# A change to a kernel

A Trainium2 kernel in raw Bass. Each change is traced through the code before it is run; then its result is given, and at the end why.

## The inputs

From the reference program:

~~~python
D_MODEL = 1024
BATCH = 1
SEQ = 256
DEPTH = 2
GRID_W = 64
CTX_LEN = 256
N_MIXERS = 2
N_A_LAYERS = (DEPTH + 1) // 2
N_B_LAYERS = DEPTH // 2
D_FF = 2816
N_MOD = 9
EPS = 1e-6
ROPE_BASE = 10000.0
Q_BLOCK = 128
NEG_INF = -1e30
A_HEADS = 8
A_HEAD_DIM = 64
A_V_DIM = 2 * A_HEAD_DIM
A_QKV_COLS = 3 * A_HEADS * A_V_DIM
A_WIDTH = A_HEADS * A_V_DIM
B_Q_HEADS = 16
B_KV_HEADS = 4
B_HEAD_DIM = 64
B_GROUP = B_Q_HEADS // B_KV_HEADS
B_QKV_COLS = (B_Q_HEADS + 2 * B_KV_HEADS) * B_HEAD_DIM
B_WIDTH = B_Q_HEADS * B_HEAD_DIM
WINDOW = 128
BAND_BLOCK = 128
DEPTH_2 = 1
N_HEADS_DIL = 6
N_HEADS_MOBA = 6
N_HEADS_MEM = 4
N_HEADS_MIX = N_HEADS_DIL + N_HEADS_MOBA + N_HEADS_MEM
HEAD_DIM = D_MODEL // N_HEADS_MIX
W_DIL = N_HEADS_DIL * HEAD_DIM
W_MOBA = N_HEADS_MOBA * HEAD_DIM
W_MEM = N_HEADS_MEM * HEAD_DIM
MIX_WIDTH = W_DIL + W_MOBA + W_MEM
IN_WIDTH = 3 * W_DIL + 3 * W_MOBA + W_MEM
DIL_CONFIGS = ((128, 1), (512, 4), (2048, 16))
MOBA_BLOCK = 256
MOBA_TOPK = 3
def setup_inputs(seed=0):
    out = dict(first_inputs(seed))
    for name, value in second_inputs(seed + 1).items():
        if name != "x":
            out[name + "_2"] = value
    return out
def setup_inputs(seed=0):
    import zlib
    import numpy as np
    out = dict(_drawn_inputs(seed))
    spreads = {}
    factors = {'a_q_gain': 2.822,
     'a_k_gain': 2.705,
     'b_q_gain': 7.103,
     'b_k_gain': 7.031,
     'b_sink': 8.0,
     'qg_dil_2': 5.651,
     'kg_dil_2': 5.344,
     'qg_moba_2': 5.583,
     'kg_moba_2': 5.316,
     'qg_mem_2': 4.609,
     'kg_mem_2': 4.853,
     'g_memtok_2': 3.481,
     'og_dil_2': 15.614,
     'og_moba_2': 15.169,
     'og_mem_2': 20.372,
     'g_ffn_2': 11.875}
    for name, (base, spread) in spreads.items():
        noise = np.random.default_rng([zlib.crc32(name.encode()), seed]).standard_normal(out[name].shape)
        drawn = base * np.exp(spread * noise) if base else spread * noise
        out[name] = jnp.asarray(drawn.astype(out[name].dtype))
    for name, factor in factors.items():
        out[name] = (out[name] * factor).astype(out[name].dtype)
    return out
~~~

## The kernel

This version passes the check below. Parts that the changes do not touch are left out, as marked.

~~~python
from contextlib import ExitStack
import concourse.bass as bass
from concourse import mybir
F32 = mybir.dt.float32
F32R = mybir.dt.float32r
F16 = mybir.dt.float16
U32 = mybir.dt.uint32
ACT = mybir.ActivationFunctionType
ALU = mybir.AluOpType
AX_X = mybir.AxisListType.X
P = 128
D = 1024
KC = D // P
NT = 256
# ... lines 15 to 28 left out
ADA_PART = (14, 12, 10)
# ... lines 30 to 40 left out
TOKENS_PER_GROUP = 4
ROUTE_CHUNKS = 44
EXP_CHUNKS = 32
SPREAD_GROUPS = 256 // TOKENS_PER_GROUP
EARLY_CHUNKS = ROUTE_CHUNKS + SPREAD_GROUPS
GATE_SCALE = 2.0 ** 15
# ... lines 47 to 88 left out
    return first, at
RING, N_RING = ring_plan()
ADA_FROM, ADA_TO = RING["pair_a"], RING["pair_a"] + ADA_TILES * len(HOSTED["pair_a"])
def is_ada(t):
    return ADA_FROM <= t < ADA_TO
def split_at(t):
    return t - max(0, min(t, ADA_TO) - ADA_FROM)
def ada_source(g):
    part = 0 if g < ADA_PART[0] else 1 if g < ADA_PART[0] + ADA_PART[1] else 2
    return FIRST[f"ada{part}"] + ADA_TILES * (g - sum(ADA_PART[:part]))
def program(nc, w_stream, x_in, mem_in, small_in, const_in, rope_in, fan_in, mask_in, bias_in, sub_in, gelu_dram, out):
    with ExitStack() as ctx:
        def sb(name, shape, at, dt=F32):
            return nc.alloc_sbuf_tensor_at(name, shape, dt, offset=at)
        def sem(name):
            return ctx.enter_context(nc.semaphore(name))
        KB = 1024
        base = 1152
        raw = sb("raw", [P, R, D], base)
        w_hi = sb("w_hi", [P, R, D], base + 16 * KB, F32R)
        w_lo = sb("w_lo", [P, R, D], base + 32 * KB, F32R)
        X = sb("X", [P, HALVES, KC, NT], base + 48 * KB)
        H = sb("H", [P, HALVES, 2, KC, NT], base + 64 * KB, F32R)
        x_squares = sb("x_squares", [P, KC, 2 * NT], base + 64 * KB)
        gates_at = base + 80 * KB
        arena = base + 96 * KB
        scratch = arena + 88 * KB
        act_hi = sb("act_hi", [P, FC, 2 * NT], arena, F32R)
        act_lo = sb("act_lo", [P, FC, 2 * NT], arena + 44 * KB, F32R)
        Q = sb("Q", [P, KC, 2 * NT], arena)
        K = sb("K", [P, KC, 2 * NT], arena + 16 * KB)
        V = sb("V", [P, 4, D], arena + 32 * KB)
        Qc = sb("Qc", [P, KC, NT], arena)
        Kc = sb("Kc", [P, KC, NT], arena + 8 * KB)
        Vc = sb("Vc", [P, 2, D], arena + 16 * KB)
        bias = sb("bias", [P, 12, 2, NT], arena + 24 * KB)
        pT = sb("pT", [P, 2, 2 * D], arena + 48 * KB)
        probs = sb("probs", [P, 3, 2, 512], arena + 64 * KB)
        logits_b = sb("logits_b", [P, 2, 2, 512], arena + 24 * KB)
        logits_c = sb("logits_c", [P, 2, 2, NT], arena + 76 * KB)
        rope = sb("rope", [P, 2, 512], arena + 80 * KB)
        mask = sb("mask", [P, 2, 512], arena + 84 * KB)
        sub = sb("sub", [P, PEER_ROWS, P], arena)
        S = sb("S", [P, 2, PEER_ROWS, P], arena + 8 * KB)
        cand = sb("cand", [P, 2, 8, 256], arena + 24 * KB)
        match = sb("match", [P, 8, TOPK, TOPK], arena + 40 * KB)
        top_v = sb("top_v", [P, 2, PEER_ROWS, TOPK], arena + 48 * KB)
        top_i = sb("top_i", [P, 2, PEER_ROWS, TOPK], arena + 50 * KB, U32)
        top_f = sb("top_f", [P, 2, PEER_ROWS, TOPK], arena + 52 * KB)
        best_v = sb("best_v", [P, 2, 8, TOPK], arena + 54 * KB)
        best_i = sb("best_i", [P, 2, 8, TOPK], arena + 55 * KB, U32)
        half_i = sb("half_i", [P, 2, 2, P], arena + 56 * KB, U32)
        half_f = sb("half_f", [P, 2, 2, P], arena + 58 * KB)
        sel = sb("sel", [P, 2, 2, P], arena + 60 * KB)
        gate_tok = sb("gate_tok", [P, 2, P], arena + 62 * KB)
        gate_sum = sb("gate_sum", [P, 2, 2, 8], arena + 63 * KB)
        stage_raw = sb("stage_raw", [P, 2, 512], scratch)
        stage_sq = sb("stage_sq", [P, 2, 512], scratch + 4 * KB)
        stage_rs = sb("stage_rs", [P, 2, 512], scratch + 8 * KB)
        stage_y = sb("stage_y", [P, 2, 512], scratch + 12 * KB)
        ada_rows = sb("ada_rows", [P, 512], scratch + 12 * KB)
        ada_start = sb("ada_start", [P, ADA_TILES * len(ADA_ORDER), D], arena)
        start_rows = sb("start_rows", [P, START_BATCHES, 512], arena + 64 * KB)
        ada_side = sb("ada_side", [P, 2, D], scratch + 4 * KB)
        part = sb("part", [P, 2, 512], scratch + 16 * KB)
        mem_squares = sb("mem_squares", [P, KC, NT], arena + 80 * KB)
        mem_rs = sb("mem_rs", [P, NT], arena + 87 * KB)
        stage_z = sb("stage_z", [P, 2, 512], scratch + 16 * KB)
        consts = sb("consts", [P, 4, P], scratch + 20 * KB)
        ident, ones, ones_head, rot = (consts[:, n, :] for n in range(4))
        small = sb("small", [P, N_SMALL], scratch + 22 * KB)
        mod = sb("mod", [P, 2, ADA_CHUNKS, 2], scratch + 24 * KB + 64)
        tiny = sb("tiny", [P, 64], scratch + 25 * KB + 192)
        turn_sign = tiny[:, 48:49]
        strip_sum = sb("strip_sum", [P, C_AT + 2], scratch + 22 * KB + 2016)
        cs = sb("cs", [P, KC, C_AT + STRIP], scratch + 25 * KB + 448)
        mem = sb("mem", [P, KC, NT], scratch + 27 * KB + 128)
        dens = sb("dens", [P, KC, 4, 2], scratch + 35 * KB + 128)
        o_sums = sb("o_sums", [P, KC, 4], scratch + 35 * KB + 384)
        o_root = sb("o_root", [P, KC, 4], scratch + 35 * KB + 512)
        row_pick = sb("row_pick", [P, 2 * BATCH_MAX - 1 + STRIP], scratch + 35 * KB + 640)
        G = sb("G", [P, P, NT], gates_at)
        peer_at = gates_at + 128 * KB
        idx_T = sb("idx_T", [P, 3, NT], peer_at)
        iota = sb("iota", [P, P], peer_at + 3 * KB)
        spread1 = sb("spread1", [P, 2, TOKENS_PER_GROUP, 2, P], peer_at + 4 * KB, F16)
# ... lines 175 to 181 stand in the diff
        pw_hi = sb("pw_hi", [P, 2, NT], peer_at + 4 * KB, F32R)
        pw_lo = sb("pw_lo", [P, 2, NT], peer_at + 6 * KB, F32R)
        zeros = sb("zeros", [P, 512], peer_at + 12 * KB)
        ident_kept = sb("ident_kept", [P, P], peer_at + 14 * KB)
        sums_tok = sb("sums_tok", [P, 2, D], base)
        bank = [ctx.enter_context(nc.psum_tensor(f"bank{n}", [P, 512], F32)) for n in range(8)]
        in_loaded = sem("in_loaded")
        x_loaded = sem("x_loaded")
        rows_ready = sem("rows_ready")
        turned = sem("turned")
        mod_stored = sem("mod_stored")
        cs_ready = sem("cs_ready")
        mod_ready = sem("mod_ready")
        mem_split = sem("mem_split")
        raw_loaded = [sem(f"raw_loaded{s}") for s in range(R)]
        hi_ready = sem("hi_ready")
        lo_ready = sem("lo_ready")
        tile_used = sem("tile_used")
        x_done = sem("x_done")
        sq_ready = sem("sq_ready")
        x_squared = sem("x_squared")
        x_added = sem("x_added")
        x_summed = sem("x_summed")
        sq_used = sem("sq_used")
        x_sq_ready = sem("x_sq_ready")
        x_sums_ready = sem("x_sums_ready")
        acc_ready = sem("acc_ready")
        half_done = sem("half_done")
        mem_sums = sem("mem_sums")
        mem_sq = sem("mem_sq")
        mem_loaded = sem("mem_loaded")
        ada_in = [sem(f"ada_in{n}") for n in range(len(ADA_ORDER))]
        side_loaded = [sem(f"side_loaded{n}") for n in range(2)]
        side_added = sem("side_added")
        part_summed = sem("part_summed")
        ada_done = sem("ada_done")
        rs_ready = sem("rs_ready")
        mem_root = sem("mem_root")
        z_ready = sem("z_ready")
        y_ready = sem("y_ready")
        hh_ready = sem("hh_ready")
        hl_ready = sem("hl_ready")
        silu_done = sem("silu_done")
        a_ready = sem("a_ready")
        act_hi_ready = sem("act_hi_ready")
        act_lo_ready = sem("act_lo_ready")
        dve_chain = sem("dve_chain")
        act_chain = sem("act_chain")
        table_loaded = sem("table_loaded")
        const_made = sem("const_made")
        lam_ready = sem("lam_ready")
        out_stored = sem("out_stored")
        gelu_stored = [sem(f"gelu_stored{q}") for q in range(R)]
        gelu_loaded = [sem(f"gelu_loaded{q}") for q in range(R)]
        stage_sems = {}
        def of(stage, name):
            key = f"{stage}_{name}"
            if key not in stage_sems:
                stage_sems[key] = sem(key)
            return stage_sems[key]
        def sm(name, c=0, n=1):
            at = SMALL[name][0] + c
            return small[:, at:at + n]
        def h_ap(kind, c, halves):
            return H[:, :, kind, c, :] if halves == "LC" else H[:, "LC".index(halves), kind, c, :]
        def cols(buf, halves):
            return buf.rearrange("p (a n) -> p a n", a=2) if halves == "LC" else buf[:, 0:NT]
        def width(halves):
            return NT * len(halves)
        def mod_col(layer, which, c, half):
            return mod[:, layer, which * KC + c, half:half + 1]
        def x_src(halves):
            return lambda c: X[:, :, c, :] if halves == "LC" else X[:, 0, c, :]
        def modulated(layer, shift, scale):
            return (lambda c, half: mod_col(layer, scale, c, half)), (lambda c, half: mod_col(layer, shift, c, half))
        def gain(name, per_chunk=True):
            return (lambda c, half: sm(name, c if per_chunk else 0)), None
        whole = [(list(range(KC)), D)]
        NORMS = {}
        chunk_at = summed_at = own_at = shifted_at = group_at = 0
# ... lines 262 to 421 left out
        def _(sp):
# ... lines 423 to 427 left out
            def fetch(to, n):
                return sp.dma_start(to, w_stream[bass.ds(n, 1)].rearrange("o p n -> p (o n)"))
# ... lines 430 to 499 left out
        def _(act):
            chain = [0]
            def link(ins):
                chain[0] += 1
                ins.then_inc(act_chain, 1)
                act.wait_ge(act_chain, chain[0])
# ... lines 506 to 526 left out
            def root_of(to, src, bias):
                link(nc.scalar.activation(to, src, ACT.Ln, bias=bias))
# ... lines 529 to 618 left out
            def ffn(f, halves, update):
# ... lines 620 to 625 left out
                link(nc.scalar.activation(tiny[:, 8:9], tiny[:, 0:1], ACT.Silu))
                def chunks(i, side, done):
# ... lines 628 to 639 left out
                    if f == 0 and isinstance(i, int) and i == 0:
# ... lines 641 to 643 left out
                        link(nc.scalar.activation(tiny[:, 8:9], tiny[:, 0:1], ACT.Silu))
# ... lines 645 to 690 left out
            def attend_a():
# ... lines 692 to 719 left out
                def root(n, heads):
                    act.wait_ge(of("pair_a", "var_ready"), n + 1)
                    part = o_root[:, heads[0]:heads[-1] + 1, :]
                    root_of(part, part, tiny[:, 1:2]).then_inc(of("pair_a", "root_ready"), 1)
# ... lines 724 to 875 left out
            def gelu_table():
                link(nc.scalar.activation(tiny_gelu, zeros[:, 0:1], ACT.Gelu))
# ... lines 878 to 882 left out
            def gelu_out(i, q, first=False, at=0):
# ... lines 884 to 889 left out
                act.dma_start(gelu_dram[bass.ds(c, 1)].rearrange("o p n -> p (o n)"), gelu[:, q, :]
# ... lines 891 to 902 left out
            for n in range(3):
                act.wait_ge(of("peer", "idx_tr"), n + 1)
                nc.scalar.activation(idx_T[:, n, :], bank[n][:, 0:NT], ACT.Copy).then_inc(of("peer", "idx_ready"), 1)
            def gates_out(k, b, tok):
                act.wait_ge(of("peer", "spread"), k + 1)
                nc.scalar.activation(G[:, :, bass.ds(tok, TOKENS_PER_GROUP)],
                                     bank[b][:, :].rearrange("p (q e) -> p e q", q=TOKENS_PER_GROUP), ACT.Copy,
                                     scale=1.0 / GATE_SCALE).then_inc(of("peer", "gates"), 1)
            def spread_step(i, q, first=False):
                k = R * i + q
                early(i, q, at=ROUTE_CHUNKS)
                if not (first and q == 0):
                    gates_out(k - 1, (q - 1) % R, TOKENS_PER_GROUP * (k - 1))
# ... lines 916 to 923 left out
            def load_gelu(i, q):
                act.dma_start(gelu_in[:, q, :], gelu_dram[bass.ds(R * i + q, 1)].rearrange("o p n -> p (o n)")
# ... lines 926 to 929 left out
            for k in (SPREAD_GROUPS - 2, SPREAD_GROUPS - 1):
                gates_out(k, k % R, TOKENS_PER_GROUP * k)
# ... lines 932 to 976 left out
        def _(dve):
            chain = [0]
            def link(ins):
                chain[0] += 1
                ins.then_inc(dve_chain, 1)
                dve.wait_ge(dve_chain, chain[0])
            def split(t, i=0, per=0):
# ... lines 984 to 989 left out
                nc.vector.tensor_tensor(w_lo[:, s, :], raw[:, s, :], w_hi[:, s, :].bitcast(F32), ALU.subtract
                                        ).then_inc(lo_ready, 1)
            def batch_store(host):
# ... lines 993 to 997 left out
                nc.vector.tensor_tensor(to, src, added[:, :, :, None].to_broadcast([P, n, 4, 2]), ALU.add
                                        ).then_inc(mod_stored, 1)
            def start_store(b):
# ... lines 1001 to 1003 left out
                for n in range(2):
                    g = ADA_ORDER[2 * b + n]
                    ins = nc.vector.tensor_tensor(to[:, g, :, :], src[:, n, :, :],
                                                  added[:, g, :][:, :, None].to_broadcast([P, 4, 2]), ALU.add)
                ins.then_inc(mod_stored, 1)
            def norm(name, after={}):
# ... lines 1010 to 1012 left out
                def low(c):
# ... lines 1014 to 1018 left out
                    nc.vector.tensor_tensor(h_ap(1, c, hv), cols(y, hv), h_ap(0, c, hv).bitcast(F32), ALU.subtract
                                            ).then_inc(hl_ready, 1)
                for g, (chunks, _) in enumerate(n["groups"]):
                    rs = stage_rs[:, g % 2, :]
                    dve.wait_ge(rs_ready, n["group_at"] + g + 1)
                    for c in chunks:
                        if c >= 4:
                            dve.wait_ge(hl_ready, n["chunk_at"] + c - 3)
                        if n["shift"] is None:
                            ins = nc.vector.scalar_tensor_tensor(out=cols(z_buf(c), hv), in0=n["src"](c),
                                                                 scalar=n["scale"](c, 0), in1=cols(rs, hv),
                                                                 op0=ALU.mult, op1=ALU.mult)
                        else:
                            ins = nc.vector.tensor_tensor(cols(z_buf(c), hv), n["src"](c), cols(rs, hv), ALU.mult)
# ... lines 1033 to 1039 left out
            def norm_by_halves(name, split_next, rest_of_update):
# ... lines 1041 to 1043 left out
                def z(step):
# ... lines 1045 to 1047 left out
                    nc.vector.tensor_tensor(z_buf(c)[:, half_cols("LC"[half])], X[:, half, c, :], stage_rs[:, half, 0:NT],
                                            ALU.mult).then_inc(z_ready, 1)
                def low(step):
# ... lines 1051 to 1053 left out
                    nc.vector.tensor_tensor(H[:, half, 1, c, :], stage_y[:, c % 2, half_cols("LC"[half])],
                                            H[:, half, 0, c, :].bitcast(F32), ALU.subtract).then_inc(hl_ready, 1)
# ... lines 1056 to 1076 left out
            def update(m, half, src, gate):
                return nc.vector.scalar_tensor_tensor(out=X[:, half, m, :], in0=src, scalar=gate, in1=X[:, half, m, :],
                                                      op0=ALU.mult, op1=ALU.add)
# ... lines 1080 to 1084 left out
            def late_rows(stage, u, half, gate, per):
                for m in range(KC - late(u), KC):
# ... lines 1087 to 1090 left out
                    update(m, "LC".index(half), late_bank(u, m, half)[:, half_cols(half)],
                           gate(m, "LC".index(half))).then_inc(x_done, 1)
            def rows_out(stage, u, gate, per):
                halves, n = UPDATES[u]
                for m in range(KC):
# ... lines 1096 to 1099 left out
                    if m < KC - n:
                        dve.wait_ge(tile_used, RING[stage] + per * (m + 1))
                        for half in range(len(halves)):
                            ins = update(m, half, bank[4 + m % 4][:, half * NT:(half + 1) * NT], gate(m, half))
                        ins.then_inc(x_done, 1)
                if n:
                    late_rows(stage, u, "L", gate, per)
            def ffn(f, layer, which, halves, up):
                w = width(halves)
                t0, t1 = RING[f"wi{f}"], RING[f"wo{f}"]
                def side_tile(j, n):
                    before = groups_before(f)
                    dve.wait_ge(side_loaded[n % 2], 16 * (2 * before + n // 2 + 1) + 32 * j)
                    for k in range(2):
                        for v in range(2):
                            add = 4 * n + 2 * k + v
                            src, scale = ada_side[:, n % 2, k * 512:(k + 1) * 512], cs[:, 2 * n + k, C_AT + v:C_AT + v + 1]
                            if add >= 2:
                                dve.wait_ge(side_added, SIDE_ADDS * before + add - 1 + SIDE_ADDS * j)
                                ins = nc.vector.scalar_tensor_tensor(out=part[:, v, :], in0=src, scalar=scale,
                                                                     in1=part[:, v, :], op0=ALU.mult, op1=ALU.add)
                            else:
                                if not (isinstance(j, int) and before + j == 0):
                                    dve.wait_ge(part_summed, before + j)
                                ins = nc.vector.tensor_scalar(part[:, v, :], src, scale, None, ALU.mult)
                            ins.then_inc(side_added, 1)
                def chunks(i, side, done):
                    for jj in range(2):
# ... lines 1128 to 1135 left out
                        nc.vector.tensor_tensor(stage_y[:, jj, 0:w], stage_raw[:, jj, 0:w], bank[2 * jj + 1][:, 0:w],
                                                ALU.mult).then_inc(a_ready, 1)
# ... lines 1138 to 1140 left out
                        nc.vector.tensor_tensor(act_lo[:, 2 * i + jj, 0:w], stage_y[:, jj, 0:w],
                                                act_hi[:, 2 * i + jj, 0:w].bitcast(F32), ALU.subtract
# ... lines 1143 to 1145 left out
                    if f == 0 and isinstance(i, int) and i == 0:
                        dve.wait_ge(mem_root, 1)
                        link(nc.vector.reciprocal(mem_rs[:, :], mem_rs[:, :]))
                        for c in range(KC):
                            ins = nc.vector.scalar_tensor_tensor(out=mem[:, c, :], in0=mem[:, c, :],
                                                                 scalar=sm("g_mem", c), in1=mem_rs[:, :],
                                                                 op0=ALU.mult, op1=ALU.mult)
# ... lines 1153 to 1169 left out
            def project(stage, early=None):
# ... lines 1171 to 1178 left out
                def scaled(k):
# ... lines 1180 to 1186 left out
                    nc.vector.scalar_tensor_tensor(out=to, in0=stage_raw[:, k % 2, 0:w], scalar=sm(t["gain"]), in1=rs,
                                                   op0=ALU.mult, op1=ALU.mult).then_inc(of(stage, "y_ready"), 1)
                def second(k):
# ... lines 1190 to 1203 left out
                    else:
# ... lines 1205 to 1207 left out
                        link(nc.vector.stream_shuffle(stage_z[:, 0, 0:w], stage_y[:, y % 2, 0:w], HALF_TURN))
                        link(nc.vector.tensor_tensor(stage_z[:, 0, 0:w], stage_z[:, 0, 0:w], rope[:, 1, 0:w], ALU.mult))
                        dve.wait_ge(of(stage, "cos_ready"), y)
                        if t["to"] == "K2":
                            link(nc.vector.tensor_tensor(stage_z[:, 0, 0:w], stage_z[:, 0, 0:w], stage_z[:, 1, 0:w],
# ... lines 1213 to 1256 left out
            def signed_rope(loaded):
                dve.wait_ge(table_loaded, loaded)
                link(nc.vector.tensor_scalar(rope[:, 1, :], rope[:, 1, :], turn_sign, None, ALU.mult))
            def attend_a():
# ... lines 1261 to 1271 left out
                def weigh(u):
# ... lines 1273 to 1277 left out
                    link(nc.vector.reciprocal(ratio, dens[:, p, q, 1:2]))
                    link(nc.vector.scalar_tensor_tensor(out=ratio, in0=ratio, scalar=tiny[:, 6:7], in1=dens[:, p, q, 0:1],
                                                        op0=ALU.mult, op1=ALU.mult))
                    nc.vector.scalar_tensor_tensor(out=probs[:, r, 0, 0:hi - lo], in0=probs[:, r, 1, 0:hi - lo], scalar=ratio,
                                                   in1=probs[:, r, 0, 0:hi - lo], op0=ALU.mult, op1=ALU.add
# ... lines 1283 to 1287 left out
                def variance(heads):
                    part = slice(heads[0], heads[-1] + 1)
                    dve.wait_ge(of("pair_a", "o_summed"), heads[-1] + 1)
                    link(nc.vector.tensor_tensor(o_root[:, part, :], dens[:, part, :, 0], dens[:, part, :, 0], ALU.mult))
                    nc.vector.scalar_tensor_tensor(out=o_root[:, part, :], in0=o_root[:, part, :], scalar=EPS,
                                                   in1=o_sums[:, part, :], op0=ALU.mult, op1=ALU.add
# ... lines 1294 to 1296 left out
                def scaled(c):
                    dve.wait_ge(of("pair_a", "o_ready"), c + 1)
                    o = Q[:, c, :].rearrange("p (q e) -> p q e", q=4)
                    nc.vector.tensor_tensor(o, o, o_root[:, c, :][:, :, None].to_broadcast([P, 4, P]), ALU.mult
                                            ).then_inc(of("pair_a", "o_scaled"), 1)
                def low(c):
                    dve.wait_ge(of("pair_a", "oh_ready"), c + 1)
                    nc.vector.scalar_tensor_tensor(out=h_ap(1, c, "LC"), in0=cols(head_bank(c), "LC"), scalar=sm("a_sub"),
                                                   in1=h_ap(0, c, "LC").bitcast(F32), op0=ALU.mult, op1=ALU.subtract
                                                   ).then_inc(of("pair_a", "ol_ready"), 1)
                dve.wait_ge(lam_ready, 2)
                link(nc.vector.tensor_tensor(tiny[:, 6:7], tiny[:, 5:6], tiny[:, 4:5], ALU.subtract))
                link(nc.vector.tensor_scalar(tiny[:, 6:7], tiny[:, 6:7], -LAM_INIT, None, ALU.add))
# ... lines 1310 to 1342 left out
            def attention(pair):
                plan = PAIRS[pair]
                units, per = plan["units"], plan["per"]
                def maxima(u):
# ... lines 1347 to 1366 left out
                    link(ins)
                    if pair == "pair_b":
                        nc.vector.tensor_tensor(tiny[:, 28 + 2 * b:30 + 2 * b], sm("sink", 2 * p, 2), top, ALU.subtract)
                    nc.vector.tensor_scalar(tiny[:, 16 + 2 * b:18 + 2 * b], top, -1.0, None,
                                            ALU.mult).then_inc(of(pair, "max_ready"), 1)
                def weigh(u):
# ... lines 1373 to 1378 left out
                    if pair == "pair_b":
                        link(nc.vector.tensor_tensor(den, den, tiny[:, 36 + 2 * r:38 + 2 * r], ALU.add))
                    link(nc.vector.reciprocal(den, den))
                    for c in range(2):
                        ins = nc.vector.tensor_scalar(probs[:, r, c, 0:n], probs[:, r, c, 0:n], den[:, c:c + 1],
                                                      None, ALU.mult)
                    ins.then_inc(of(pair, "w_ready"), 1)
                def low(p):
                    dve.wait_ge(of(pair, "o_ready"), p + 1)
                    nc.vector.tensor_tensor(H[:, 0, 1, p, :], value_bank(pair, p)[:, 0:NT], H[:, 0, 0, p, :].bitcast(F32),
                                            ALU.subtract).then_inc(of(pair, "ol_ready"), 1)
# ... lines 1390 to 1400 left out
            def project_out(stage, gate, halves, up):
                rows_out(stage, up, lambda m, half: sm("one") if gate is None else mod_col(gate, 5, m, half), 1)
            nc.vector.memset(zeros[:, :], 0.0)
            nc.vector.memset(cs[:, :, :], 0.0)
            link(nc.vector.memset(row_pick[:, :], 0.0))
            nc.vector.memset(row_pick[:, 2 * BATCH_MAX - 1:2 * BATCH_MAX], 1.0)
            link(nc.vector.memset(tiny[:, :], 0.0))
# ... lines 1408 to 1411 left out
            for n in range(2):
                ins = nc.vector.tensor_tensor_reduce(stage_z[:, n, 0:HEAD], lam[:, 2 * n, :], lam[:, 2 * n + 1, :],
                                                     1.0, 0.0, ALU.mult, ALU.add, tiny[:, 2 + n:3 + n])
            ins.then_inc(lam_ready, 1)
            nc.vector.tensor_scalar(sm("a_q"), sm("a_q"), SCALE, None, ALU.mult)
            link(nc.vector.tensor_scalar(sm("a_sub"), sm("a_sub"), 1.0 - LAM_INIT, None, ALU.mult))
            nc.vector.tensor_reduce(strip_sum[:, :], ident.rearrange("p (n w) -> p w n", w=STRIP)[:, 0:C_AT + 2, :], AX_X,
                                    ALU.add).then_inc(cs_ready, 1)
            def adjust(layer, ones_more, halved, chunks=range(KC)):
                for which in ones_more:
                    part = mod[:, layer, which * KC + chunks[0]:which * KC + chunks[-1] + 1, :]
                    ins = nc.vector.tensor_scalar(part, part, 1.0, None, ALU.add)
                for which in halved:
                    part = mod[:, layer, which * KC:(which + 1) * KC, :]
                    ins = nc.vector.tensor_scalar(part, part, 0.5, None, ALU.mult)
                return ins
            def first_norm():
                n = NORMS["pre0"]
                rs = stage_rs[:, 0, :]
                def z(c):
                    if c >= 4:
                        dve.wait_ge(hl_ready, c - 3)
                    nc.vector.tensor_tensor(cols(z_buf(c), "LC"), X[:, :, c, :], cols(rs, "LC"), ALU.mult).then_inc(z_ready, 1)
                def shifted(c):
                    for half in range(HALVES):
                        ins = nc.vector.tensor_scalar(stage_y[:, c % 2, half * NT:(half + 1) * NT],
                                                      z_buf(c)[:, half * NT:(half + 1) * NT], n["scale"](c, half),
                                                      n["shift"](c, half), ALU.mult, ALU.add)
                    ins.then_inc(y_ready, 1)
                def low(c):
                    dve.wait_ge(y_ready, c + 1)
                    dve.wait_ge(hh_ready, c + 1)
                    nc.vector.tensor_tensor(h_ap(1, c, "LC"), cols(stage_y[:, c % 2, :], "LC"), h_ap(0, c, "LC").bitcast(F32),
                                            ALU.subtract).then_inc(hl_ready, 1)
# ... lines 1446 to 1480 left out
            link(nc.vector.tensor_reduce(turn_sign, rot, AX_X, ALU.add, negate=True))
# ... lines 1482 to 1503 left out
            nc.vector.tensor_tensor(H[:, 1, 1, :, :], mem[:, :, :], H[:, 1, 0, :, :].bitcast(F32), ALU.subtract
# ... lines 1505 to 1509 left out
            steps()
            dve.wait_ge(of("pair_c", "o_ready"), KC)
            norm("og_c")
            project_out("out_c", None, "L", 6)
            norm("ffn_c")
            project("peer_q")
            def best16(rows):
                def each(op):
                    for row in rows:
                        ins = op(*row)
                    link(ins)
                each(lambda s, v, ix: nc.vector.max(v[:, 0:8], s))
                each(lambda s, v, ix: nc.vector.max_index(ix[:, 0:8], v[:, 0:8], s))
                each(lambda s, v, ix: nc.vector.match_replace(s, v[:, 0:8], s, -3.0e38))
                each(lambda s, v, ix: nc.vector.max(v[:, 8:16], s))
                each(lambda s, v, ix: nc.vector.max_index(ix[:, 8:16], v[:, 8:16], s))
            own_lows = [n for n in range(ROUTE_CHUNKS) if not any(n in steps for steps in POOL_LOWS)]
            def route_low(n):
                t = RING["peer"] + AHEAD + n
                if n == 0 or n - 1 not in own_lows:
                    dve.wait_ge(lo_ready, split_at(t))
                split(t)
            dve.wait_ge(of("peer_q", "z_ready"), PEER_ROWS)
            best16([(S[:, t, r, :], top_v[:, t, r, :], top_i[:, t, r, :]) for t in range(2) for r in range(PEER_ROWS)])
            link(nc.vector.tensor_copy(top_f[:, :, :, :], top_i[:, :, :, :]))
            for t in range(2):
                pair = top_v[:, t, :, :].rearrange("p (h a) k -> p h a k", a=2)
                for h in range(8):
                    ins = nc.vector.tensor_tensor(
                        cand[:, t, h, :].rearrange("p (a b) -> p a b", a=TOPK),
                        pair[:, h, 0, :][:, :, None].to_broadcast([P, TOPK, TOPK]),
                        pair[:, h, 1, :][:, None, :].to_broadcast([P, TOPK, TOPK]), ALU.add)
                    if h % 4 == 3:
                        route_low(own_lows[2 * t + h // 4])
            link(ins)
            best16([(cand[:, t, h, :], best_v[:, t, h, :], best_i[:, t, h, :]) for t in range(2) for h in range(8)])
            for t in range(2):
                flat_i = best_i[:, t, :, :].rearrange("p h k -> p (h k)")
                nc.vector.tensor_scalar(half_i[:, t, 0, :], flat_i, 4, None, ALU.logical_shift_right)
                ins = nc.vector.tensor_scalar(half_i[:, t, 1, :], flat_i, 15, None, ALU.bitwise_and)
            link(ins)
            link(nc.vector.tensor_copy(half_f[:, :, :, :], half_i[:, :, :, :]))
            for t in range(2):
                ins = nc.vector.tensor_tensor(gate_tok[:, t, :].rearrange("p (h k) -> p h k", k=TOPK),
                                              best_v[:, t, :, :], best_v[:, t, :, 0:1].to_broadcast([P, 8, TOPK]),
                                              ALU.subtract)
            link(ins)
            nc.vector.tensor_copy(best_v[:, :, :, :].rearrange("p t h k -> p t (h k)"), gate_tok[:, :, :]
                                  ).then_inc(of("peer", "top_ready"), 1)
            count = iota[:, 0:TOPK]
            dve.wait_ge(of("peer", "iota_ready"), 1)
            for t in range(2):
                for a in range(2):
                    for n in own_lows[4 + 4 * (2 * t + a):][:2]:
                        route_low(n)
                    link(nc.vector.tensor_tensor(
                        match[:, :, :, :],
                        half_f[:, t, a, :].rearrange("p (h k) -> p h k", k=TOPK)[:, :, :, None].to_broadcast(
                            [P, 8, TOPK, TOPK]),
                        count[:, None, None, :].to_broadcast([P, 8, TOPK, TOPK]), ALU.is_equal))
                    keys = top_f[:, t, :, :].rearrange("p (h a) j -> p h a j", a=2)[:, :, a, :]
                    link(nc.vector.tensor_tensor(match[:, :, :, :], match[:, :, :, :],
                                                 keys[:, :, None, :].to_broadcast([P, 8, TOPK, TOPK]), ALU.mult))
                    for n in own_lows[4 + 4 * (2 * t + a) + 2:][:2]:
                        route_low(n)
                    ins = nc.vector.tensor_reduce(sel[:, a, t, :].rearrange("p (h k) -> p h k", k=TOPK),
                                                  match[:, :, :, :], AX_X, ALU.add)
                    link(ins)
            for n in own_lows[20:]:
                route_low(n)
            dve.wait_ge(of("peer", "exp_ready"), 1)
            for t in range(2):
                ins = nc.vector.tensor_reduce(gate_sum[:, 0, t, :], best_v[:, t, :, :], AX_X, ALU.add)
            link(ins)
            link(nc.vector.reciprocal(gate_sum[:, 1, :, :], gate_sum[:, 0, :, :]))
            for t in range(2):
                ins = nc.vector.tensor_tensor(gate_tok[:, t, :].rearrange("p (h k) -> p h k", k=TOPK),
                                              best_v[:, t, :, :],
                                              gate_sum[:, 1, t, :][:, :, None].to_broadcast([P, 8, TOPK]), ALU.mult)
            ins.then_inc(of("peer", "routed"), 1)
# ... lines 1590 to 1598 stand in the diff
                if not (first and q < 2):
                    dve.wait_ge(of("peer", "spread"), k - 1)
                tok = TOKENS_PER_GROUP * k
# ... lines 1602 to 1611 stand in the diff
                onehots(0, q, True)
            with dve.Fori(1, SPREAD_GROUPS // R) as i:
                for q in range(R):
                    onehots(i, q, False)
            t0 = RING["peer"]
            t1, t2 = t0 + EARLY_CHUNKS, t0 + 2 * EARLY_CHUNKS
            def weight(c, b, src):
                nc.vector.tensor_tensor(pw[:, b, :], src, G[:, c, :], ALU.mult).then_inc(of("peer", "w_ready"), 1)
            def weight_low(c, b):
                dve.wait_ge(of("peer", "w_hi"), c + 1)
                nc.vector.tensor_tensor(pw_lo[:, b, :], pw[:, b, :], pw_hi[:, b, :].bitcast(F32), ALU.subtract
                                        ).then_inc(of("peer", "w_lo"), 1)
            def early_weight(i, q):
                dve.wait_ge(gelu_loaded[q], 16 * i + 16)
                weight(R * i + q, q % 2, gelu_in[:, q, :])
            dve.wait_ge(of("peer", "gates"), NT // TOKENS_PER_GROUP)
            early_weight(0, 0)
            weight_low(0, 0)
            early_weight(0, 1)
            def early_v(i, last):
                for q in range(R):
                    if not (last and q + 1 >= R):
                        weight_low(R * i + q + 1, (q + 1) % 2)
                    if not (last and q + 2 >= R):
                        early_weight(i + (q + 2) // R, (q + 2) % R)
                    split(t1 + q + AHEAD, i, R)
            with dve.Fori(0, EARLY_CHUNKS // R - 1) as i:
                early_v(i, False)
            early_v(EARLY_CHUNKS // R - 1, True)
            def late_weight(c, b):
                dve.wait_ge(of("peer", "gelu"), c + 1)
                weight(c, b, gelu[:, b, :])
                weight_low(c, b)
            for b in range(2):
                split(t2 + b + AHEAD)
                late_weight(EARLY_CHUNKS + b, b)
            def two_chunks(i):
                for b in range(2):
                    t = t2 + 2 + 2 * b
                    split(t + AHEAD, i, 4)
                    split(t + 1 + AHEAD, i, 4)
                    late_weight(EARLY_CHUNKS + 2 * i + 2 + b, b)
            with dve.Fori(0, (EXPERT_CHUNKS - EARLY_CHUNKS) // 2 - 2) as i:
                two_chunks(i)
            two_chunks((EXPERT_CHUNKS - EARLY_CHUNKS) // 2 - 2)
            dve.wait_ge(tile_used, N_RING)
            for dh in range(2):
                nc.vector.tensor_copy(sums_tok[:, 1, dh * 512:(dh + 1) * 512], bank[2 + dh][:, :]
                                      ).then_inc(of("peer", "dve_tok"), 1)
            for c in range(KC):
                dve.wait_ge(of("peer", "out_turned"), c - c % 2 + 2)
                nc.vector.tensor_tensor(X[:, 0, c, :], X[:, 0, c, :],
                                        bank[4 + c // 2][:, (c % 2) * NT:(c % 2 + 1) * NT], ALU.add).then_inc(of("peer", "out_ready"), 1)
        @block.gpsimd
        def _(pool):
            def norm_by_halves(name):
                n = NORMS[name]
                for step in range(2 * KC):
                    half, c = step // KC, step % KC
                    cut = half_cols("LC"[half])
                    pool.wait_ge(z_ready, n["chunk_at"] + step + 1)
                    if step >= 2:
                        pool.wait_ge(hl_ready, n["chunk_at"] + step - 1)
                    nc.gpsimd.tensor_scalar(stage_y[:, c % 2, cut], z_buf(c)[:, cut], n["scale"](c, half),
                                            n["shift"](c, half), ALU.mult, ALU.add).then_inc(y_ready, 1)
            def norm(name):
                n = NORMS[name]
                for c in range(KC):
                    pool.wait_ge(z_ready, n["chunk_at"] + c + 1)
                    if c >= 2:
                        pool.wait_ge(hl_ready, n["chunk_at"] + c - 1)
                    for b in range(len(n["halves"])):
                        half = "LC".index(n["halves"][b])
                        cut = slice(b * NT, (b + 1) * NT)
                        ins = nc.gpsimd.tensor_scalar(stage_y[:, c % 2, cut], z_buf(c)[:, cut], n["scale"](c, half),
                                                      n["shift"](c, half), ALU.mult, ALU.add)
                    ins.then_inc(y_ready, 1)
            def project(stage):
                for t in PROJ[stage]:
                    if not t["rope"]:
# ... lines 1692 to 1696 left out
                    nc.gpsimd.tensor_tensor(stage_z[:, 1, 0:w], stage_y[:, y % 2, 0:w], rope[:, 0, 0:w], ALU.mult
                                            ).then_inc(of(stage, "cos_ready"), 1)
            def low_parts(steps):
                for n in steps:
# ... lines 1701 to 1704 left out
                    nc.gpsimd.tensor_tensor(w_lo[:, t % R, :], raw[:, t % R, :], w_hi[:, t % R, :].bitcast(F32),
                                            ALU.subtract).then_inc(lo_ready, 1)
# ... lines 1707 to 1718 left out
            nc.gpsimd.iota(iota[:, :], [[1, P]], base=0, channel_multiplier=0, allow_small_or_imprecise_dtypes=True
# ... lines 1720 to 1723 left out
        def _(pe):
# ... lines 1725 to 1756 left out
            def side_sum(f, j):
                to, first = STRIPS[f"wi{f}"], 2 * BATCH_MAX - 1
                pe.wait_ge(side_added, SIDE_ADDS * (groups_before(f) + j + 1))
                for v in range(2):
                    for half in range(2):
                        at, cut = STRIP * (2 * v + half), slice(half * NT, (half + 1) * NT)
                        ins = nc.tensor.matmul(to[at:at + STRIP, cut], row_pick[:, first - 2 * j - v:first - 2 * j - v + STRIP],
                                               part[:, v, cut], start=j == 0, stop=j == hosts(f) - 1, skip_group_check=True)
# ... lines 1765 to 2187 left out
            def spread(i, q, first):
# ... lines 2189 to 2194 left out
                for n in range(TOKENS_PER_GROUP):
                    for part in range(2):
                        ins = nc.tensor.matmul(bank[q][:, n * P:(n + 1) * P], spread2[:, q % 2, n, :],
                                               spread1[:, q % 2, n, part, :], start=part == 0, stop=part == 1)
# ... lines 2199 to 2343 left out
~~~

## The check

Each version is built for the chip and then run in the instruction-level simulator with its race detector on. The run must end, and the outputs must be finite and agree with the reference within bounds. A version can fail by a data race, a semaphore race, a deadlock, NaN or inf, wrong values, a read of memory that it has not written, or a refusal by the build. The simulator fills memory that was never written with NaN and refuses most reads of bytes that still belong to an earlier tile.

## Change 1, to the kernel above

~~~diff
--- before.py
+++ after.py
@@ -175,7 +175,7 @@
         spread2 = sb("spread2", [P, 2, TOKENS_PER_GROUP, P], peer_at + 8 * KB, F16)
         iota16 = sb("iota16", [P, P], peer_at + 10 * KB, F16)
         gate16 = sb("gate16", [P, NT], peer_at + 10 * KB + 256, F16)
-        gate_lo = sb("gate_lo", [P, NT], peer_at + 11 * KB)
+        gate_pieces = sb("gate_pieces", [P, NT, 2], peer_at + 11 * KB)
         gelu = sb("gelu", [P, R, NT], base + 56 * KB)
         gelu_in = sb("gelu_in", [P, R, NT], base + 60 * KB)
         pw = sb("pw", [P, 2, NT], peer_at + 2 * KB)
@@ -1590,9 +1590,9 @@
             nc.vector.tensor_copy(iota16[:, :], iota[:, :])
             dve.wait_ge(of("peer", "idx_ready"), 3)
             link(nc.vector.tensor_scalar(gate16[:, :], idx_T[:, 2, :], GATE_SCALE, None, ALU.mult))
-            link(nc.vector.scalar_tensor_tensor(out=gate_lo[:, :], in0=idx_T[:, 2, :], scalar=GATE_SCALE, in1=gate16[:, :],
-                                                op0=ALU.mult, op1=ALU.subtract))
-            link(nc.vector.tensor_copy(idx_T[:, 2, :], gate16[:, :]))
+            nc.vector.scalar_tensor_tensor(out=gate_pieces[:, :, 1], in0=idx_T[:, 2, :], scalar=GATE_SCALE,
+                                           in1=gate16[:, :], op0=ALU.mult, op1=ALU.subtract)
+            link(nc.vector.tensor_copy(gate_pieces[:, :, 0], gate16[:, :]))
             dve.wait_ge(lo_ready, split_at(RING["peer"] + ROUTE_CHUNKS + AHEAD))
             def onehots(i, q, first):
                 k = R * i + q
@@ -1602,10 +1602,12 @@
                 for n in range(TOKENS_PER_GROUP):
                     nc.vector.tensor_scalar(spread2[:, q % 2, n, :], iota16[:, :], idx_T[:, 1, bass.ds(tok + n, 1)], None,
                                             ALU.is_equal)
-                    for part in range(2):
-                        gate = idx_T[:, 2, bass.ds(tok + n, 1)] if part == 0 else gate_lo[:, bass.ds(tok + n, 1)]
-                        ins = nc.vector.tensor_scalar(spread1[:, q % 2, n, part, :], iota16[:, :],
-                                                      idx_T[:, 0, bass.ds(tok + n, 1)], gate, ALU.is_equal, ALU.mult)
+                for n in range(TOKENS_PER_GROUP):
+                    ins = nc.vector.scalar_tensor_tensor(
+                        out=spread1[:, q % 2, n, :, :], in0=iota16[:, None, :].to_broadcast([P, 2, P]),
+                        scalar=idx_T[:, 0, bass.ds(tok + n, 1)],
+                        in1=gate_pieces[:, bass.ds(tok + n, 1), :].rearrange("p n g -> p (n g)")[:, :, None].to_broadcast([P, 2, P]),
+                        op0=ALU.is_equal, op1=ALU.mult)
                 ins.then_inc(of("peer", "gated"), 1)
                 split(RING["peer"] + ROUTE_CHUNKS + q + AHEAD, i, R)
             for q in range(R):
~~~

### Trace

1. The diff, hunk by hunk.
 - Hunk 1: `gate_lo` [P, NT] F32 at `peer_at + 11 * KB` becomes `gate_pieces` [P, NT, 2] F32 at the same offset.
 - Hunk 2: the residual goes to `gate_pieces[:, :, 1]`, without `link`. The fp16 gate is widened into `gate_pieces[:, :, 0]`, with `link`. `idx_T[:, 2, :]` is no longer rewritten.
 - Hunk 3: the two-part `tensor_scalar` loop becomes one `scalar_tensor_tensor` per token. It writes `spread1[:, q % 2, n, :, :]` from a broadcast `iota16` and a broadcast `gate_pieces` slice. The `spread2` writes stay in a first loop. The increment of `gated` stays on the last instruction.

2. Bytes per partition in the peer area, relative to `peer_at`.
 - `idx_T`: 3*256*4 = 3072, so [0, 3072).
 - `iota`: [3072, 3584).
 - `spread1`: 2*4*2*128*2 = 4096, so [4096, 8192).
 - `spread2`: 2*4*128*2 = 2048, so [8192, 10240).
 - `iota16`: [10240, 10496).
 - `gate16`: 256 fp16 values, so [10496, 11008).
 - Old `gate_lo`: [11264, 12288).
 - New `gate_pieces`: 256*2*4 = 2048, so [11264, 13312).
 - `zeros`, [P, 512] F32 at `peer_at + 12 * KB`: [12288, 14336).
 - `ident_kept`: [14336, 14848).
 The new tensor covers [12288, 13312), which is `zeros[:, 0:256]`. The old one ended exactly where `zeros` begins. The top of SBUF does not move.

3. What lands there? Token t occupies bytes 11264 + 8t and up. Byte 12288 is t = 128, so tokens 128 to 255 put their high and low pieces over `zeros[:, 0]` to `zeros[:, 255]`. Both writes of hunk 2 cover all of NT, so after them `zeros[:, 0:256]` holds gates times 2^15 and their residuals. The only printed writer of zeros is `nc.vector.memset(zeros[:, :], 0.0)` at the start. Nothing printed restores it.

4. Who reads `zeros`, and when? One reader is printed: `activation(tiny_gelu, zeros[:, 0:1], ACT.Gelu)`, which serves to bring in the table. Its calls are left out. If a call stands before the `idx_T` copies on ACT, its `link` completes it before `idx_ready` reaches 3, and DVE writes only after `dve.wait_ge(of("peer", "idx_ready"), 3)`. The value read there has no visible consumer. That reader alone would not break the output.

5. Does a one-column read explain a 512-column tensor kept beyond G? G spans `gates_at` to `gates_at + 128 * KB`, and `zeros` sits above it and above the scratch buffers, next to `ident_kept`, so it is laid out to live through the peer stage. The end of DVE's program reads the token sums from `bank[2 + dh][:, :]`, 512 columns wide. `spread` fills `bank[q]` with q in 0..3 for tokens 0 to 255, so banks 2 and 3 are used for spreading just before they become accumulators. They must be opened after the last spread.

6. How could they be opened? DVE's value phase is `with dve.Fori(0, EARLY_CHUNKS // R - 1)`. EARLY_CHUNKS = 44 + 64 = 108. If R is 4, as the 16 KB `raw` suggests, this is trips 0 to 25, then an unrolled trip 26. The first trip is not peeled. If PE has the matching loop, one body serves trips 0 and 25 and cannot carry `start=True` on the first only. A matmul of `zeros[:, 0:P]` by `zeros[:, :]` with start set would open a 512-column bank for such a loop. This is the width and lifetime that `zeros` has. PE's lines are left out, so this use is inferred and not shown.

7. What would such a matmul give now? Stationary columns 0..127 hold pieces of tokens 128 to 191, and moving columns 0..255 hold pieces of tokens 128 to 255. Every such product scales by 2^30 and is finite. The bank would start at a large sum rather than 0, and the accumulation adds to it. PE would come after spreads gated by `gated`, itself after the DVE writes, so the read is ordered: wrong values, not a race.

8. Is hunk 2 ordered within DVE? `gate16` is linked before both readers. The residual write is unlinked, followed by a linked copy to the interleaved other words, which do not overlap it. The first `onehots` reads `gate_pieces` after the chain wait on that copy and after the `lo_ready` wait. The Trainium skill says that one intervening DVE op, or the semaphore, removes the stale same-engine read. Here the copy lies between the residual's writer and its readers.

9. Is the new instruction legal and equal? `in0` is [P, 2, 128] with step 0 in its part dimension. `in1` for tok + n selects two adjacent fp32 words and repeats each 128 times. `out` is two adjacent 128-element rows of fp16. The scalar is one fp32 column. All start in partition quadrant 0 of SBUF, so the two-input hang clause is not met. First trip: k = 0, tokens 0..3. A middle one: k = 30, tokens 120..123, elements 240..247. Last: k = 63, tokens 252..255, final element 511. All are in bounds. Part 0 gives (iota == idx) * gate16, exact in fp16, and part 1 gives the rounded residual, as before.

10. Does slot reuse survive? The wait `of("peer", "spread"), k - 1` still precedes both loops. At k = 2 it asks for 1, which frees slot 0. The last `scalar_tensor_tensor` carries `gated`, and PE reads both parts after it. DVE's strict FIFO places the `spread2` writes earlier. `idx_T[:, 2, :]` keeps raw gates, and its former reader in `onehots` is gone.

11. Weighing. The new arithmetic, shapes and ordering close. The certain fact is that `gate_pieces` overwrites the first half of `zeros` for the rest of the kernel. The printed Gelu read tolerates that. The size and position of `zeros`, with the unpeeled value loop, point to a late use that opens accumulators. The forecast is finite but wrong output, with a pass possible if the unseen lines never read `zeros` after the route.

Verdict before the run: it gives wrong values (chance of passing: 17 in 100).

### Result

The version read memory that it had not written, or went out of bounds.

~~~text
RuntimeError: Attempt to read data for sbuf tensor zeros_120 (id: 77) accessed memory that's potentially conflicting with
  - gate_pieces_114 (line 102, 
~~~

## Trying a fix

Step 2 found it: the message's `zeros_120` and `gate_pieces_114` are the tensors whose spans meet over [12288, 13312). The list is cut after line 102. `gate_pieces` must end at byte 12288; two-byte pieces make it 1024 bytes, `gate_lo`'s old size, moving nothing else.

~~~diff
--- before.py
+++ after.py
@@ -176,5 +176,5 @@
         iota16 = sb("iota16", [P, P], peer_at + 10 * KB, F16)
         gate16 = sb("gate16", [P, NT], peer_at + 10 * KB + 256, F16)
-        gate_pieces = sb("gate_pieces", [P, NT, 2], peer_at + 11 * KB)
+        gate_pieces = sb("gate_pieces", [P, NT, 2], peer_at + 11 * KB, F16)
         gelu = sb("gelu", [P, R, NT], base + 56 * KB)
         gelu_in = sb("gelu_in", [P, R, NT], base + 60 * KB)
~~~

The tensor now covers [11264, 12288), so `zeros` keeps its bytes. The high piece is already fp16, and the residual is rounded to fp16 at its write instead of at the write of `spread1`, which gives the same value. The remaining risks are the unlinked interleaved write and the broadcast fp16 second input, which the first fault may have hidden; both look sound from steps 8 and 9. Chance of passing: 88 in 100.

The patched version passed the check.

The run confirms that the fp16 `gate_pieces`, ending where `zeros` begins, is accepted and that the outputs agree with the reference; the patched version was not run on a chip. The patch cures the fault and adds no order. It gives up only the fp32 storage of the pieces, whose products went to the fp16 `spread1` anyway. The run does not show which instruction reads `zeros`.

## Why change 1 failed

The check refuses most reads of bytes that still belong to an earlier tile, and by the message that includes bytes last written under another tensor's name. Before the change the layout alone protected these lines: `gate_lo` ended where `zeros` begins.

On a chip the zeros would truly be replaced by gates and residuals. Harm depends on the unnamed reader: the printed Gelu read has no visible consumer, while a matmul operand would corrupt sums. Not run.

The trace in hindsight. Steps 2 and 3 had the cause, with correct bytes. The error is in the classification. Step 4 ended with "That reader alone would not break the output", and step 7 with "wrong values, not a race". Both judged the read only by the value it would deliver, and assumed that the run would go on to the comparison. Either such read of the overwritten part of `zeros`, harmless or not, stops the run before the outputs are compared. Step 11 repeated the slip: it forecast wrong values, with a pass as the alternative, and never weighed a refused read, although it called the overwrite certain.

Steps 5 to 7 spent their effort on an inferred matmul reader. Whether it is an ordinary matmul or the printed Gelu read does not alter the class of failure. Steps 8 to 10 hold: the patched version keeps the unlinked residual write, the broadcast `scalar_tensor_tensor` and the slot waits, with fp16 pieces in place of fp32, and it passes.

To carry over. When a change enlarges a tensor at a fixed offset, compare its new span in bytes with that of every tensor that is still live. If they overlap, a later read of the overwritten bytes under the old name, unless they were first written again under that name, is in most cases refused as an access fault before any value is compared.
